# A change to a kernel

A Trainium2 kernel in raw Bass. Each change is traced through the code before it is run; then its result is given, and at the end why.

## The inputs

From the reference program:

~~~python
D_MODEL = 1024
BATCH = 1
SEQ = 512
DEPTH = 2
DEC_BATCH = 8
DEC_SEQ = 1
PAST_LEN = 256
PAGE_SIZE = 128
N_HEADS = 16
HEAD_DIM = D_MODEL // N_HEADS
N_KV = 4
HPG = N_HEADS // N_KV
N_BRANCH = 3
CMP_BLOCK = 32
CMP_HIDDEN = HEAD_DIM
SEL_BLOCK = 64
TOP_N = 16
WINDOW = 512
N_BUCKETS = 32
MAX_EXACT = N_BUCKETS // 2
MAX_DISTANCE = 1024
CONV_W = 3
D_FF = 256 * ((8 * D_MODEL // 3 + 255) // 256)
N_A = DEPTH // 2
N_B = DEPTH - N_A
Q_BLOCK = 32
EPS = 1e-6
kernel_name = 'yoco_shortconv_nsa_decoder_step'
_drawn_inputs = setup_inputs
def setup_inputs(seed: int = 0) -> dict:
    key = jax.random.key(seed)
    ks = iter(jax.random.split(key, 40))
    D = D_MODEL
    def nrm(shape, scale):
        return jax.random.normal(next(ks), shape, jnp.float32) * scale
    n_pages = PAST_LEN // PAGE_SIZE
    n_used = DEC_BATCH * n_pages
    n_pool = n_used + n_used // 4
    win_buf = min(WINDOW, PAST_LEN)
    return {
        'x_prompt': nrm((BATCH, SEQ, D), 1.0),
        'x_sample': nrm((DEC_BATCH, DEC_SEQ, D), 1.0),
        'c_prompt': nrm((BATCH, D), 1.0),
        'c_sample': nrm((DEC_BATCH, D), 1.0),
        'cache_kv': nrm((n_pool, PAGE_SIZE, 4, N_KV, HEAD_DIM), 1.0),
        'cache_win': nrm((DEC_BATCH, win_buf, 2, N_KV, HEAD_DIM), 1.0),
        'state_conv_a': nrm((N_A, DEC_BATCH, CONV_W - 1, D), 1.0),
        'state_ffn_conv': nrm((DEPTH, DEC_BATCH, CONV_W - 1, 2 * D_FF), 1.0),
        'page_table': jax.random.permutation(next(ks), n_pool)[:n_used].reshape(DEC_BATCH, n_pages).astype(jnp.int32),
        'mod_w': nrm((DEPTH, 2, D, 3 * D), 0.5 * D ** -0.5),
        'mod_b': nrm((DEPTH, 2, 3 * D), 0.01),
        'norm_g': 1.0 + nrm((DEPTH, 4, D), 0.05),
        'a_w_in': nrm((N_A, D, 3 * D), D ** -0.5),
        'a_conv_w': nrm((N_A, CONV_W, D), CONV_W ** -0.5),
        'a_conv_b': nrm((N_A, D), 0.01),
        'a_w_out': nrm((N_A, D, D), D ** -0.5),
        'kv_mod_w': nrm((D, 2 * D), 0.5 * D ** -0.5),
        'kv_mod_b': nrm((2 * D,), 0.01),
        'kv_norm_g': 1.0 + nrm((D,), 0.05),
        'w_kv': nrm((D, 6 * N_KV * HEAD_DIM), D ** -0.5),
        'cmp_pe': nrm((2, CMP_BLOCK, HEAD_DIM), 0.1),
        'cmp_w1': nrm((2, CMP_BLOCK * HEAD_DIM, CMP_HIDDEN), (CMP_BLOCK * HEAD_DIM) ** -0.5),
        'cmp_w2': nrm((2, CMP_HIDDEN, HEAD_DIM), CMP_HIDDEN ** -0.5),
        'b_w_qg': nrm((N_B, D, N_HEADS * HEAD_DIM + N_BRANCH * N_HEADS), D ** -0.5),
        'b_w_out': nrm((N_B, N_HEADS * HEAD_DIM, D), (N_HEADS * HEAD_DIM) ** -0.5),
        'rel_bias': nrm((N_BUCKETS, N_HEADS), 0.5),
        'ffn_w_up': nrm((DEPTH, D, 2 * D_FF), D ** -0.5),
        'ffn_conv_w': nrm((DEPTH, CONV_W, 2 * D_FF), CONV_W ** -0.5),
        'ffn_conv_b': nrm((DEPTH, 2 * D_FF), 0.01),
        'ffn_w_down': nrm((DEPTH, D_FF, D), D_FF ** -0.5),
    }
def setup_inputs(seed=0):
    import zlib
    import numpy as np
    out = dict(_drawn_inputs(seed))
    spreads = {}
    factors = {'a_conv_b': 8.0, 'kv_mod_b': 4.819, 'ffn_conv_b': 8.0}
    for name, (base, spread) in spreads.items():
        noise = np.random.default_rng([zlib.crc32(name.encode()), seed]).standard_normal(out[name].shape)
        drawn = base * np.exp(spread * noise) if base else spread * noise
        out[name] = jnp.asarray(drawn.astype(out[name].dtype))
    for name, factor in factors.items():
        out[name] = (out[name] * factor).astype(out[name].dtype)
    return out
~~~

## The kernel

This version passes the check below. Parts that the changes do not touch are left out, as marked.

~~~python
import math
from contextlib import ExitStack
import numpy as np
import concourse.bass as bass
from concourse import mybir
D = 1024
NP = 512
NS = 8
NT = NP + NS
HALF = NT // 2
KT = D // 128
FF = 2816
# ... lines 13 to 27 left out
UNITS = [("mix_in", 24), ("mix_out", 8), ("up00", 22), ("down00", 8), ("up01", 22), ("down01", 8),
         ("kv", 12), ("q", 8), ("attn_out", 8), ("up10", 22), ("down10", 8), ("up11", 22), ("down11", 8)]
# ... lines 30 to 51 left out
def constants():
    ident = np.eye(128, dtype=np.float32)
# ... lines 54 to 74 left out
    return dict(c_ident=ident, c_line=line, c_srow=srow, c_smask=smask, c_rep=rep, c_blk=blk)
def decoder_step(nc, A, O):
# ... lines 77 to 83 left out
    with ctx:
        base = (nc.sbuf_base + 63) // 64 * 64
        at = [base]
        def place(name, shape, dt=f32, offset=None):
            n = int(np.prod(shape[1:])) * 4
            if offset is None:
# ... lines 90 to 97 left out
        h_hi, h_at = place("h_hi", (128, KT, NT), f32r)
        h_lo = keep("h_lo", 128, KT, NT, dt=f32r)
# ... lines 100 to 105 left out
        ident = keep("ident", 128, 128)
# ... lines 107 to 122 left out
        pti = keep("pti", 1, 16, dt=i32)
# ... lines 124 to 137 left out
            def put(name, *shape, dt=f32):
                t, off = place(name, shape, dt, pos[0])
                pos[0] += (int(np.prod(shape[1:])) * 4 + 31) // 32 * 32
                assert pos[0] <= nc.sbuf_usable_end, (name, pos[0])
                return t
            put.pos = pos
            return put
        put = layer(z_at)
# ... lines 146 to 156 left out
        put = layer(h_at)
# ... lines 158 to 161 left out
        put = layer(z_at)
# ... lines 163 to 176 left out
        put = layer(a_at)
# ... lines 178 to 186 left out
        put = layer(g_at)
        wg_hi = put("wg_hi", 128, KT, 48, dt=f32r)
        wg_lo = put("wg_lo", 128, KT, 48, dt=f32r)
        put = layer(n_at)
        Ss = [put(f"Ss{s}", 128, 512) for s in range(2)]
        Pb = [put(f"Pb{s}", 128, 512) for s in range(4)]
        PTb += [put(f"PTb{s}", 128, 512) for s in range(2, 4)]
        assert put.pos[0] <= n_end
        put = layer(n_at + NT * 4)
        hx = put("hx", 128, 2, 80)
        hy = put("hy", 128, 2, 80)
        hz = put("hz", 128, 2, 80)
        per_ = put("per_", 32, 128)
# ... lines 200 to 208 stand in the diff
        line2 = place("line2", (33, 1024), f32, z_at + 4 * (NT + 1536) * 4)[0]
        gT = place("gT", (48, NT), f32, n_at + 2 * NT * 4)[0]
        qT = place("qT", (128, KT, NT), f32, o_at)[0]
        put = layer(a_at)
        vblk = put("vblk", 128, 2, 512)
        cm = put("cm", 128, 64)
        cd = put("cd", 128, 64)
        put = layer(n_at + 6 * NT * 4)
        pcT = [put(f"pcT{s}", 128, 512) for s in range(2)]
        assert put.pos[0] <= n_end
        put = layer(z_at + 16512)
        vld = [put(f"vld{s}", 128, 4, 256) for s in range(4)]
        put = layer(h_at)
# ... lines 222 to 225 left out
        put = layer(n_at + 1216)
# ... lines 227 to 231 left out
        put = layer(z_at + 8320 + 64)
# ... lines 233 to 237 left out
        put = layer(a_at)
        pTm = put("pTm", 128, 4, NS * 128)
        put = layer(z_at)
# ... lines 241 to 244 left out
        pm = [ctx.enter_context(nc.psum_tensor(f"pm{s}", [128, 512], f32))[:, :] for s in range(2)]
        prod = [p[:, PSO:PSO + NT] for p in pu]
        pnb = [pn[:, 0:512], pn[:, 512:1024]]
        def mod_places(q):
# ... lines 249 to 251 left out
            elif k in (0, 1, 3) and c >= 4:
                out, tr = pm[q % 2], pnb[q % 2]
# ... lines 254 to 270 left out
        def turns(e, count, body, first=False):
            if first:
                body(0, True)
            with e.Fori(1 if first else 0, count) as i:
                body(i, False)
        def hold(e, semaphore, value):
            e.wait_ge(semaphore, value)
            e.sem_inc(S["passed"], 1)
        class Chain:
# ... lines 280 to 289 left out
            def turns(self, count, per, body, first=False, last=False):
                if first:
                    body(0, True)
                start, end = 1 if first else 0, count - 1 if last else count
                k0 = self.n
                with self.e.Fori(start, end) as i:
                    self.n, self.off = 0, k0 + (i - start) * per
                    body(i, False)
                    assert self.n == per, (self.n, per)
                self.off, self.n = 0, k0 + (end - start) * per
                if last:
                    body(count - 1, False, True)
        names = """passed consts_in tables_in x_in tr_done tr_taken_a tr_taken_v ones_set tab_set prep_done
            lines_out mod_in_z0 mod_in_z1 mod_in_z2 mod_in_h0 mod_in_h1 mod_in_w0 mod_in_w1 mod_done mod_row mod_t mod_kept
            w_landed0 w_landed1 w_hi_ready w_lo_ready unit_done out_taken
            sq_ready sq_added norm_done rs_ready rms_ready
            t_ready hf_ready hhi_ready hlo_ready x_updated dve_seq
# ... lines 307 to 313 stand in the diff
            S_done S_biased P_ready PT_done PT_kept_a PT_kept_v O_done O_kept cc_ready crep_done crep_kept pair_done
            c_max c_exp c_prob c_tr c_trk vrep_done v_blk c_out c_added
            sk_in0 sk_in1 sk_in2 sk_in3 sk_tr sk_sb q_zero q_set s_sc sn_done sS_bias s_exp s_p sP_tr sP_kept
            p_zero p_set sv_in0 sv_in1 sv_in2 sv_in3 sv_done oR_kept oR_tr oS_done oh_ready olo_ready
            y_tr y_kept y_out0 y_out1 ys_out win_out kvp_out""".split()
        S = {n: sem(n) for n in names}
        w_mod = A["mod_w"].rearrange("l s (k p) n -> (l s) p k n", p=128)
# ... lines 321 to 326 left out
        w_qg = A["b_w_qg"][0].rearrange("(k p) n -> p k n", p=128)
        w_bout = A["b_w_out"][0].rearrange("(g f p d) n -> f d g p n", g=2, f=2, p=4)
        block = ctx.enter_context(nc.Block())
        def w_wait(e, phase, i, s):
            e.wait_ge(S[f"w_landed{s}"], W0[phase] + WI[phase] * (i + 1))
# ... lines 332 to 340 left out
        def _(sp):
            for t, n in ((ident, "c_ident"), (srow, "c_srow"), (smask, "c_smask"), (rep, "c_rep"), (blk, "c_blk"),
# ... lines 343 to 345 left out
            sp.dma_start(pti[:, :], A["page_table"].rearrange("a b -> (a b)").unsqueeze(0)).then_inc(S["consts_in"], 16)
# ... lines 347 to 384 left out
            def weights(phase, i, s, src, first=False):
                if not first:
                    hold(sp, S["w_lo_ready"], UBASE[phase] + 2 * i + s - 1)
                k = KOF[phase]
                sp.dma_start(w_raw[s][:, 0:k, :], src).then_inc(S[f"w_landed{s}"], 16)
            def mix_in_w(i, first, units=range(6)):
                for u in units:
                    part = (1, 2, 0)[u % 3]
                    col = part * D + (2 * i + u // 3) * 128
                    if not (first and u < 2):
                        hold(sp, S["w_lo_ready"], 6 * i + u - 1)
# ... lines 396 to 402 left out
            def out_w(phase, view):
                def body(i, first):
                    for s in range(2):
                        weights(phase, i, s, view[:, :, bass.ds(256 * i + 128 * s, 128)])
                turns(sp, 4, body)
            def up_w(phase, l, hh, between=None):
                def body(i, first):
                    for s in range(2):
                        weights(phase, i, s, w_up[l, :, :, bass.ds((hh * FH + i) * 128 + s * FF, 128)])
                body(0, True)
                if between is not None:
                    between()
                with sp.Fori(1, FH) as i:
                    body(i, False)
            def ffn_w(l, between):
                for hh in range(2):
                    up_w(f"up{l}{hh}", l, hh, between if hh == 0 else None)
# ... lines 420 to 423 left out
                mod_weights(q)
            def mods_ffn0():
                sp.wait_ge(S["unit_done"], UBASE["up00"])
                for q in range(8, 12):
                    mod_weights(q)
            ffn_w(0, mods_ffn0)
            sp.wait_ge(S["unit_done"], UBASE["down01"])
# ... lines 431 to 442 stand in the diff
                for f in range(2):
                    sp.dma_start(w1b[64 * f:64 * f + 64, :, 64 * f:64 * f + 64],
                                 A["cmp_w1"][c].rearrange("(r d) n -> d r n", d=64)).then_inc(S["cmpw_in"], 16)
# ... lines 446 to 457 stand in the diff
                    for q in range(14, 16):
# ... lines 459 to 473 stand in the diff
            sp.wait_ge(S["lines_out"], 16)
            def q_weights(T):
                gp, it = divmod(T, 2)
                for u in range(2):
                    sp.wait_ge(S["w_lo_ready"], UBASE["q"] + 2 * T + u - 1)
                    for f in range(2):
                        col = (8 * gp + 4 * f + 2 * it + u) * 64
                        sp.dma_start(w_raw[u][:, 0:KT, 64 * f:64 * f + 64], w_qg[:, :, col:col + 64])\
# ... lines 482 to 502 left out
            for part, done, ld in (("k", "sk_tr", kld), ("v", "sv_done", vld)):
                kv = 0 if part == "k" else 1
# ... lines 505 to 507 left out
                def cached_rows(i, first):
                    for s in range(4):
                        if not first:
                            hold(sp, S[done], 4 * i + s - 3)
                        for g in range(2):
                            v = sp.value_load(pti[0:1, bass.ds(8 * i + 2 * s + g, 1)], min_val=0, max_val=19)
                            src = A["cache_kv"][bass.ds(v, 1), :, 2 + kv].rearrange("o p g d -> (o p) (g d)")
                            sp.dma_start(ld[s][:, g, :], src).then_inc(S[f"s{part}_in{s}"], 16)
                        src = A["cache_win"][bass.ds(4 * i + s, 1), :, kv].rearrange("o (g p) h d -> (o p) g (h d)", p=128)
                        sp.dma_start(ld[s][:, 2:4, :], src).then_inc(S[f"s{part}_in{s}"], 16)
                turns(sp, 2, cached_rows, first=True)
            sp.wait_ge(S["mod_done"], 22)
            def bout(i, first):
                for s in range(2):
                    hold(sp, S["w_lo_ready"], UBASE["attn_out"] + 2 * i + s - 1)
# ... lines 523 to 526 left out
            turns(sp, 4, bout)
# ... lines 528 to 535 left out
            for i in range(4):
                hold(sp, S["y_kept"], 2 * i + 2)
# ... lines 538 to 544 left out
        def _(pe):
            mm = nc.tensor.matmul
            banks = [pnb[0], pnb[1], pm[0], pm[1]]
            group = [0]
            def tr_group(tiles):
# ... lines 550 to 553 left out
                for src in tiles:
                    k, n = src.shape[0], src.free_size()
                    last = nc.tensor.transpose(banks[t % 4][0:n, col:col + k], src, ident[0:k, 0:k])
# ... lines 557 to 574 left out
            def norm_sum(m):
                for src, name, value in ((sq, "sq_added", 8 * m + 7), (sqt[1], "sq_ready", 8 * m + 8)):
                    pe.wait_ge(S[name], value)
                    for hh in range(2):
                        last = mm(pn[:, PSO + HALF * hh:PSO + HALF * (hh + 1)], ones[:, :], src[:, HALF * hh:HALF * (hh + 1)],
                                  start=(src is sq), stop=(src is not sq))
                        if src is not sq:
# ... lines 582 to 592 left out
            def mod_product(q, tiles=range(KT)):
                where = MODS[q][2]
                use = sum(1 for m in MODS[:q] if m[2] == where)
                pe.wait_ge(S[f"mod_in_{where}"], 16 * (use + 1))
                if q >= 2:
                    pe.wait_ge(S["mod_row"], q - 1)
                for k in tiles:
                    j = k % 4
                    last = mm(mod_places(q)[0][32 * j:32 * j + 32, :], PT[:, R_C + k:R_C + k + 249:8], mw[where][:, k, :],
                              start=(k < 4), stop=(k >= 4))
                if k == KT - 1:
                    last.then_inc(S["mod_done"], 1)
            def mod_transpose(q):
                row, tr = mod_places(q)[1:]
                pe.wait_ge(S["mod_row"], q + 1)
                if q >= 2:
                    pe.wait_ge(S["mod_kept"], q - 1)
                for t in range(4):
                    last = mm(tr[:, NC9 * t:NC9 * t + NC9], row[:, 128 * t:128 * t + 128], sel9[:, :], start=True, stop=True)
                last.then_inc(S["mod_t"], 1)
            def mod_pair(q):
                for step in (mod_product, mod_transpose):
                    step(q)
                    step(q + 1)
            def mod_boundary(q, m, extra=None):
                mod_product(q)
                norm_sum(m)
                mod_product(q + 1)
                mod_transpose(q)
                mod_product(q + 2)
                mod_transpose(q + 1)
                if extra is not None:
                    extra()
                mod_product(q + 3)
                mod_transpose(q + 2)
                norm_tiles(m + 1, range(4))
                mod_transpose(q + 3)
                norm_tiles(m + 1, range(4, KT))
            pe.wait_ge(S["tr_taken_a"], 8)
            pe.wait_ge(S["tr_taken_v"], 7)
            mod_pair(0)
# ... lines 634 to 640 stand in the diff
                    slot = s
                    if not (isinstance(n, int) and n < 2):
                        pe.wait_ge(S["out_taken"], n - 1)
                else:
# ... lines 645 to 652 stand in the diff
                        for h in hs:
                            for c in range(2):
                                last = mm(pu[slot][:, PSO + HALF * c:PSO + HALF * (c + 1)], w[:, k, :],
                                          h[:, k, HALF * c:HALF * (c + 1)],
# ... lines 657 to 667 stand in the diff
            def ffn(l, q):
                gates = MOD_AT[2 * l + 1] + 4
                pe.wait_ge(S["rs_ready"], 4 * l + 3)
                pe.wait_ge(S["s_taken"], 1 + l)
                mod_product(gates)
                mod_product(gates + 1)
                def gate_transposes():
                    mod_transpose(gates)
                    mod_transpose(gates + 1)
                for hh in range(2):
                    if hh == 0:
                        phase(f"up{l}0", h_hi, h_lo, waits=[("hlo_ready", 9 * q + 2)], extra=gate_transposes)
                    else:
                        phase(f"up{l}1", h_hi, h_lo)
                    phase(f"down{l}{hh}", act_hi, act_lo, waits=[("act_lo_done", FH * (2 * l + hh) + 1)])
            def kept_rows(p):
                pe.wait_ge(S["up10_kept"], 44 * (p + 1))
                for k in range(5):
                    bank = pm[0] if k < 4 else pm[1]
                    last = nc.tensor.transpose(bank[0:88, 128 * (k % 4):128 * (k % 4) + 128],
                                               up10[:, 2 * k:2 * k + 2, :].rearrange("p a b -> p (a b)"), ident[:, :])
                last.then_inc(S["s_tr"], 1)
            def mix_in(i, first):
                for u in range(6):
                    unit("mix_in", 3 * i + u // 2, u % 2, h_hi, h_lo, waits=[("hlo_ready", 2)] if first and u == 0 else ())
                    if first and u == 2:
                        mod_pair(4)
            turns(pe, 4, mix_in, first=True)
            phase("mix_out", act_hi, act_lo, waits=[("mix_lo", 1)])
            pe.wait_ge(S["out_taken"], UBASE["up00"])
            pe.wait_ge(S["z10_kept"], KT)
            nc.tensor.transpose(pm[0][0:80, 0:128], z10[:, :, :].rearrange("p a b -> p (a b)"), ident[:, :])\
# ... lines 700 to 702 left out
            pe.wait_ge(S["out_taken"], UBASE["kv"])
            def first_kept_rows():
                pe.wait_ge(S["s_taken"], 1)
                kept_rows(0)
            mod_boundary(12, 3, extra=first_kept_rows)
            def block_bias(first, last):
                for r in range(first, last):
                    x0 = 32 * (r - 15) + 481
                    prev = mm(pm[0][:, 16 * r:16 * r + 16], line2[:, x0:x0 + 128], tabp[:, :], start=True, stop=True)
                if last == 28:
# ... lines 713 to 721 stand in the diff
            ordered = [tiles[2 * KV_SLOTS.index(sl) + g] for sl in range(6) for g in range(2)]
            for s3 in range(3):
                for i in range(4):
                    tr_group([ordered[4 * s3 + k][:, 128 * i:128 * i + 128] for k in range(4)])
            for s3 in range(3):
                t = group[0]
                pe.wait_ge(S["tr_taken_a" if t % 2 == 0 else "tr_taken_v"], (t - 4) // 2 + 1)
                for k in range(4):
                    last = nc.tensor.transpose(banks[t % 4][0:NS, 128 * k:128 * k + 128], ordered[4 * s3 + k][:, NP:NT],
                                               ident[:, :])
                last.then_inc(S["tr_done"], 1)
                group[0] += 1
# ... lines 734 to 751 stand in the diff
                    pe.wait_ge(S["cmp_kept"], 1)
                nc.tensor.transpose(pnb[1][:, 0:32], per_[:, :], ident[0:32, 0:32]).then_inc(S["pe_tr"], 1)
                pe.wait_ge(S["cmpw_in"], 64 * (c + 1))
# ... lines 755 to 767 stand in the diff
            for gp in range(2):
# ... lines 769 to 775 stand in the diff
            for k in range(KT):
                pe.wait_ge(S["hlo_ready"], 9 * 3 + 2 + k)
                for w, hs in ((wg_hi, (h_hi, h_lo)), (wg_lo, (h_hi,))):
                    for h in hs:
                        for c in range(2):
                            last = mm(pu[1][0:48, PSO + HALF * c:PSO + HALF * (c + 1)], w[:, k, :],
                                      h[:, k, HALF * c:HALF * (c + 1)], start=(k == 0 and w is wg_hi and h is h_hi),
                                      stop=(k == KT - 1 and w is wg_lo))
# ... lines 784 to 792 left out
            for P in range(PAIRS):
                if P == 1:
                    pe.wait_ge(S["g_kept"], 1)
                unit("q", P // 2, P % 2, h_hi, h_lo)
                if P == 1:
                    pe.wait_ge(S["g_rt"], 1)
                    for i in range(4):
                        nc.tensor.transpose(pm[0][:, 48 * i:48 * i + 48], gT[:, 128 * i:128 * i + 128], ident[0:48, 0:48])
                    nc.tensor.transpose(pm[0][0:NS, 192:240], gT[:, NP:NT], ident[0:48, 0:48]).then_inc(S["g_tr"], 1)
# ... lines 802 to 816 left out
            def flip(s):
                i = place_of(s)[2]
                for f in range(2):
# ... lines 820 to 822 left out
                    for j in range(i + 1):
                        last = nc.tensor.transpose(pm[f][:, 128 * j:128 * j + 128],
                                                   Pb[2 * (s % 2) + f][:, 128 * j:128 * j + 128], ident[:, :])
# ... lines 826 to 838 left out
            def spread(n):
# ... lines 840 to 842 left out
                for i in range(4):
                    for f in range(2):
                        last = mm(pu[1][64 * f:64 * f + 64, 512 + 128 * i:640 + 128 * i],
                                  cc[n % 2][:, 2 * i + f:2 * i + f + 1].to_broadcast([128, 64]), ident[:, :],
# ... lines 847 to 862 left out
            mod_pair(20)
            kbanks = [pm, [pu[0][:, 0:512], pu[0][:, 512:1024]]]
            s_old, s_new = pu[1][:, 0:512], pu[1][:, 512:1024]
            def key_transposes(b):
# ... lines 867 to 871 left out
                for gp in range(2):
                    for j in range(4):
                        last = nc.tensor.transpose(kbanks[b % 2][gp][:, 128 * j:128 * j + 128],
                                                   kld[b % 4][:, j, 128 * gp:128 * gp + 128], ident[:, :])
# ... lines 876 to 897 left out
            for gp in range(2):
                for i in range(4):
                    last = nc.tensor.transpose(pm[gp][:, 128 * i:128 * i + 128],
                                               sc[:, i, 8 * gp:8 * gp + 8, :].rearrange("p e n -> p (e n)"), ident[:, :])
# ... lines 902 to 911 left out
            for j, c0 in enumerate((0, 128, 264, 392)):
                nc.tensor.transpose(pm[0][:, 128 * j:128 * j + 128], Sa[:, c0:c0 + 128], ident[:, :])
            for j, c0 in enumerate((256, 520)):
                nc.tensor.transpose(pm[1][0:8, 128 * j:128 * j + 128], Sa[:, c0:c0 + 8], ident[:, :])
            nc.tensor.transpose(pm[1][0:64, 256:384], Sa[:, 528:592], ident[:, :]).then_inc(S["sP_tr"], 1)
# ... lines 917 to 928 left out
            for gp in range(2):
                last = nc.tensor.transpose(pm[1][:, 128 * gp:128 * gp + 128], oR[:, 128 * gp:128 * gp + 128], ident[:, :])
            last.then_inc(S["oR_tr"], 1)
            pe.wait_ge(S["olo_ready"], 9)
            phase("attn_out", h_hi, h_lo)
# ... lines 934 to 940 left out
            for n in range(10):
                if n >= 4:
                    pe.wait_ge(S["y_kept"], n - 3)
                for k in range(4):
                    kk = 4 * (n % 2) + k
                    if n < 8:
                        i = n // 2
                        last = nc.tensor.transpose(banks[n % 4][:, 128 * k:128 * k + 128],
                                                   x[:, kk, 128 * i:128 * i + 128], ident[:, :])
                    else:
                        last = nc.tensor.transpose(banks[n % 4][0:NS, 128 * k:128 * k + 128], x[:, kk, NP:NT], ident[:, :])
                last.then_inc(S["y_tr"], 1)
        @block.scalar
        def _(act):
            fn = nc.scalar.activation
            banks = [pnb[0], pnb[1], pm[0], pm[1]]
            def split_hi(phase, i, s, first=False):
                w_wait(act, phase, i, s)
                if not first:
                    act.wait_ge(S["unit_done"], UBASE[phase] + 2 * i + s - 1)
                k = KOF[phase]
                fn(w_hi[s][:, 0:k, :], w_raw[s][:, 0:k, :], ACT.Copy).then_inc(S["w_hi_ready"], 1)
            def rows(first, last):
                for q in range(first, last):
                    out, row, _ = mod_places(q)
                    act.wait_ge(S["mod_done"], q + 1)
                    if q >= 2:
                        act.wait_ge(S["mod_t"], q - 1)
                    fn(row, out, ACT.Copy).then_inc(S["mod_row"], 1)
            def squares(m, waits, between={}):
                for k in range(KT):
                    for name, value in waits(k):
                        act.wait_ge(S[name], value)
                    fn(o[:, k, :], x[:, k, :], ACT.Square).then_inc(S["sq_ready"], 1)
                    if k in between:
                        rows(between[k], between[k] + 1)
# ... lines 977 to 979 left out
            def affine(q, scale, shift, gates=None):
                for k in range(KT + 1):
                    if k < KT:
                        act.wait_ge(S["t_ready"], 8 * q + k + 1)
                        if 8 * q + k >= 3:
                            act.wait_ge(S["hlo_ready"], 9 * ((8 * q + k - 3) // 8) + (8 * q + k - 3) % 8 + 2)
                        fn(hfs[k % 3][:, 0:NP], nt[k % 2][:, 0:NP], ACT.Identity, bias=shift[:, k, 0:1], scale=scale[:, k, 0:1])\
                            .then_inc(S["hf_ready"], 1)
                    if k > 0:
                        act.wait_ge(S["hf_ready"], 8 * q + k)
                        fn(h_hi[:, k - 1, 0:NP], hfs[(k - 1) % 3][:, 0:NP], ACT.Copy).then_inc(S["hhi_ready"], 1)
                    if gates is not None and k in (4, 7):
                        rows(gates + k // 7, gates + k // 7 + 1)
# ... lines 993 to 1011 left out
            rows(0, 2)
            root(0)
            rows(2, 4)
# ... lines 1015 to 1019 left out
            def mix_in(i, first, last_turn=False):
                for u in range(6):
# ... lines 1022 to 1027 left out
                    if first and u == 2:
                        rows(4, 6)
                    if part == 2:
                        hold(act, S["mixed"], j + 1)
# ... lines 1032 to 1042 left out
            act.wait_ge(S["hlo_ready"], 9)
# ... lines 1044 to 1053 left out
            def out_phase(name, m, second=False):
# ... lines 1055 to 1057 left out
                def body(i, first, last_turn=False):
                    for s in range(2):
# ... lines 1060 to 1066 left out
                        elif m is None and name in NEXT:
                            split_hi(NEXT[name], 0, s)
                        if m is not None:
                            act.wait_ge(S["sq_added"], 8 * m + k - 1)
                            hold(act, S["out_taken"], n + 1)
                            fn(sqt[s][:, :], o[:, bass.ds(k, 1), :].rearrange("p a n -> p (a n)"), ACT.Square)\
                                .then_inc(S["sq_ready"], 1)
                    if last_turn and m is not None and name in NEXT:
# ... lines 1075 to 1080 left out
            def up_phase(name, half):
                def body(i, first, last_turn=False):
# ... lines 1083 to 1098 left out
                    hold(act, S["af_ready"], j + 1)
# ... lines 1100 to 1114 left out
            def history_out(l):
# ... lines 1116 to 1118 left out
                fn(st[:, 0:4, :], pm[0][0:88, :].rearrange("p (a c) -> p a c", a=4), ACT.Copy)
                fn(st[:, 4, :], pm[1][0:88, 0:128], ACT.Copy).then_inc(S["s_taken"], 1)
# ... lines 1121 to 1127 left out
            rows(6, 8)
            root(1)
            rows(8, 9)
            squares(2, lambda k: [("x_updated", k + 2)], between={1: 9})
            act.wait_ge(S["s_tr"], 1)
            fn(st_z[:, :], pm[0][0:80, 0:128], ACT.Copy).then_inc(S["s_taken"], 1)
# ... lines 1134 to 1140 left out
            rows(12, 14)
            root(3)
            rows(14, 15)
            squares(4, lambda k: [("x_updated", 9 + k + 2)], between={1: 15})
# ... lines 1145 to 1148 left out
            for c in range(6):
                for s in range(2):
                    m = 2 * c + s
                    act.wait_ge(S["unit_done"], UBASE["kv"] + m + 1)
                    dst = okv[:, m, :] if m < 8 else kT[:, m - 8, :]
                    if m == 8:
                        act.wait_ge(S["hlo_ready"], 27)
                    fn(dst, prod[s], ACT.Copy).then_inc(S["out_taken"], 1)
                    if c < 5:
                        split_hi("kv", c + 1, s)
                    if m == 1:
                        act.wait_ge(S["cb_done"], 1)
                        for i in range(4):
                            last = fn(cb[:, i, :, :].rearrange("p e n -> p n e"),
                                      pm[0][:, 64 * i:64 * i + 256].rearrange("p (n e) -> p n e", e=16)[:, ::-1, :], ACT.Copy)
# ... lines 1164 to 1176 left out
            for c in range(2):
                def page_rows(i, first):
                    for s in range(2):
                        hold(act, S["page_tr"], 8 * c + 2 * i + s + 1)
                        fn(RT[:, :, bass.ds(NP + 512 * i + 256 * s, 256)], pm[s][:, :].rearrange("p (g n) -> p g n", g=2),
                           ACT.Copy).then_inc(S["page_rows"], 1)
                if c == 1:
                    act.wait_ge(S["hid_done"], 1)
                turns(act, 4, page_rows)
                act.wait_ge(S["pe_tr"], c + 1)
                for g in range(2):
                    last = fn(RT[:, g, 2560:2592], pnb[1][:, 0:32], ACT.Copy)
                last.then_inc(S["rt_rest"], 1)
                if c == 0:
                    act.dma_start(O["new_kv_prompt"][0].rearrange("(i p) s g d -> p i (s g d)", p=128), kvt[:, :, 0:1024])\
                       .then_inc(S["kvp_out"], 16)
                    act.dma_start(O["new_win_prompt"][0].rearrange("(i p) s g d -> p i (s g d)", p=128), kvt[:, :, 1024:1536])\
                       .then_inc(S["kvp_out"], 16)
# ... lines 1195 to 1212 stand in the diff
            split_hi("q", 0, 1)
            act.wait_ge(S["g_done"], 1)
            fn(gT[:, :], pu[1][0:48, PSO:PSO + NT], ACT.Exp, scale=-1.0).then_inc(S["g_kept"], 1)
            def queries(P):
                n = UBASE["q"] + P
                act.wait_ge(S["unit_done"], n + 1)
                fn(qT[:, P, :], prod[P % 2], ACT.Copy, scale=-0.125).then_inc(S["out_taken"], 1)
                if P < 6:
# ... lines 1221 to 1226 left out
            fn(gat[:, :, :], pm[0][:, 0:192].rearrange("p (i n) -> p i n", i=4), ACT.Copy).then_inc(S["g_kept"], 1)
            fn(gts[:, :], pm[0][0:NS, 192:240], ACT.Copy).then_inc(S["g_kept"], 1)
# ... lines 1229 to 1243 left out
            def keep_t(s):
# ... lines 1245 to 1248 left out
                fn(PTb[2 * (s % 2)][:, 0:W], pm[0][:, 0:W], ACT.Copy).then_inc(S["PT_kept_a"], 1)
# ... lines 1250 to 1266 left out
            rows(20, 22)
# ... lines 1268 to 1270 left out
            for b in range(NS):
# ... lines 1272 to 1274 left out
                for gp in range(2):
                    last = fn(ksT[b % 2][:, gp, :], (pm[gp], pu[0][:, 512 * gp:512 * gp + 512])[b % 2], ACT.Copy)
                last.then_inc(S["sk_sb"], 1)
            for gp in range(2):
                act.wait_ge(S["c_tr"], gp + 1)
                fn(pcT[gp][:, :], pm[gp], ACT.Copy).then_inc(S["c_trk"], 1)
# ... lines 1281 to 1285 left out
            fn(pTn[0:8, 0:2, :], pm[1][0:8, 0:256].rearrange("p (k r) -> p k r", k=2), ACT.Copy).then_inc(S["sP_kept"], 1)
            fn(pTn[0:64, 2, :], pm[1][0:64, 256:384], ACT.Copy).then_inc(S["sP_kept"], 1)
            act.wait_ge(S["s_sc"], NS)
            for k in range(KT):
                act.wait_ge(S["c_added"], k + 1)
                fn(h_hi[:, k, 0:NP], qT[:, k, 0:NP], ACT.Copy).then_inc(S["oh_ready"], 1)
# ... lines 1292 to 1294 left out
            for gp in range(2):
                for f in range(2):
                    r0 = 128 * gp + 32 * (2 * gp + f)
                    last = fn(oS[64 * f:64 * f + 64, 4 * gp:4 * gp + 4, :].rearrange("p q b -> p (q b)"),
                              pm[1][64 * f:64 * f + 64, r0:r0 + 32], ACT.Copy)
            last.then_inc(S["oS_done"], 1)
            act.wait_ge(S["oS_done"], 1)
            fn(h_hi[:, :, NP:NT], oS[:, :, :], ACT.Copy).then_inc(S["oh_ready"], 1)
            act.wait_ge(S["olo_ready"], 9)
            out_phase("attn_out", 5)
            rows(22, 24)
            root(5)
            rows(24, 25)
            squares(6, lambda k: [("x_updated", 18 + k + 2)], between={1: 25})
# ... lines 1309 to 1325 left out
        def _(dve):
            v = nc.vector
            banks = [pnb[0], pnb[1], pm[0], pm[1]]
# ... lines 1329 to 1340 left out
            v.tensor_reduce(sel9[:, :], ident[:, :].rearrange("p (j r) -> p r j", j=4)[:, 0:NC9, :], AX.X, ALU.add)
# ... lines 1342 to 1370 left out
            def mods(first, last):
                for q in range(first, last):
                    dve.wait_ge(S["mod_t"], q + 1)
                    ft = 24 * MODS[q][0] + 4 * MODS[q][1]
                    v.tensor_tensor(modT[:, ft:ft + 4, :], mod_places(q)[2].rearrange("p (t r) -> p t r", t=4),
                                    wide(PT[:, ft:ft + 4], NC9), ALU.add).then_inc(S["mod_kept"], 1)
# ... lines 1377 to 1385 left out
            def mean(m, during=None):
                if during is not None:
                    mods(during, during + 1)
# ... lines 1389 to 1392 left out
            def modulate(q, scale, shift):
# ... lines 1394 to 1396 left out
                ch.link(v.tensor_copy(h_hi[:, :, NP:NT], ts[:, :, :]))
                v.tensor_tensor(h_lo[:, :, NP:NT], ts[:, :, :], h_hi[:, :, NP:NT].bitcast(f32), ALU.subtract)\
                    .then_inc(S["hlo_ready"], 1)
                for k in range(KT + 2):
# ... lines 1401 to 1404 left out
                    if k > 1:
                        dve.wait_ge(S["hhi_ready"], 8 * q + k - 1)
                        v.tensor_tensor(h_lo[:, k - 2, 0:NP], hfs[(k - 2) % 3][:, 0:NP], h_hi[:, k - 2, 0:NP].bitcast(f32),
                                        ALU.subtract).then_inc(S["hlo_ready"], 1)
            def update(p, gate, kept={}):
# ... lines 1410 to 1412 left out
                for k in range(KT):
# ... lines 1414 to 1416 left out
                    if k in kept:
                        mods(kept[k], kept[k] + 1)
# ... lines 1419 to 1437 left out
            mods(0, 2)
            mean(0)
            mods(2, 4)
# ... lines 1441 to 1445 left out
            def mix(i, first):
                for e in range(2):
# ... lines 1448 to 1461 left out
                    if first and e == 0:
                        dve.wait_ge(S["hlo_ready"], 9)
                        mods(4, 6)
# ... lines 1465 to 1468 left out
            ch.turns(4, 10, mix, first=True)
# ... lines 1470 to 1475 left out
            def ffn_pairs(l, half, half_l):
                gates = MOD_AT[2 * l + 1] + 4
                def body(i, first, last=False):
# ... lines 1479 to 1491 left out
                    if first and half_l == 0:
                        mods(gates, gates + 2)
# ... lines 1494 to 1498 left out
                ch.turns(FH, 6, body, first=(half_l == 0), last=True)
# ... lines 1500 to 1525 left out
            dve.wait_ge(S["w_lo_ready"], UBASE["kv"] + 2)
            for c in range(1, 6):
                for s in range(2):
                    split_lo(UBASE["kv"] + 2 * c + s, s, KT)
            for n in range(15):
                t = 15 + n
                if t % 2 == 0:
                    continue
                dve.wait_ge(S["tr_done"], t + 1)
                if n < 12:
                    dst, src = kvt[:, n % 4, 512 * (n // 4):512 * (n // 4) + 512], banks[t % 4]
                else:
# ... lines 1538 to 1543 stand in the diff
                hid = pn[:, 0:162].rearrange("p (g n) -> p g n", g=2)
                ch.link(v.tensor_copy(hemb[:, :], pn[:, 80:81]))
                ch.link(v.tensor_scalar(hx[:, :, :], hid[:, :, 0:80], hemb[:, 0:1], None, ALU.add))
                ch.link(v.tensor_tensor(hy[:, :, :], hx[:, :, :], hx[:, :, :], ALU.mult))
                ch.link(v.tensor_tensor(hy[:, :, :], hy[:, :, :], hx[:, :, :], ALU.mult))
                v.scalar_tensor_tensor(hy[:, :, :], hy[:, :, :], 0.044715, hx[:, :, :], ALU.mult, ALU.add)\
                    .then_inc(S["hid_lin"], 1)
# ... lines 1551 to 1557 stand in the diff
            norm_scale(2, 20)
            dve.wait_ge(S["page_tr"], 16)
            sh, s_, _ = site(2)
            modulate(3, s_, sh)
            dve.wait_ge(S["g_kept"], 1)
            ch.link(v.tensor_scalar_add(gT[:, :], gT[:, :], 1.0))
            v.reciprocal(gT[:, :], gT[:, :]).then_inc(S["g_rt"], 1)
            dve.wait_ge(S["g_kept"], 3)
# ... lines 1566 to 1582 left out
            def keep_t(s):
# ... lines 1584 to 1587 left out
                v.tensor_copy(PTb[2 * (s % 2) + 1][:, 0:W], pm[1][:, 0:W]).then_inc(S["PT_kept_v"], 1)
# ... lines 1589 to 1628 left out
            rows = sc[:, :, :, :].rearrange("p i e n -> p (i e) n")
            ch.link(v.tensor_reduce(cm[:, :], rows, AX.X, ALU.max))
            ch.link(v.tensor_scalar(cm[:, :], cm[:, :], FLOOR, None, ALU.max))
            v.tensor_tensor(rows, rows, wide(cm[:, :], 16), ALU.subtract).then_inc(S["c_max"], 1)
            sample_queries()
            mods(20, 22)
# ... lines 1635 to 1642 left out
            ch.link(v.tensor_reduce(cd[:, :], rows, AX.X, ALU.add))
# ... lines 1644 to 1651 left out
            v.tensor_tensor(rows, rows, wide(cd[:, :], 16), ALU.mult).then_inc(S["c_prob"], 1)
# ... lines 1653 to 1681 left out
            for b in range(NS):
                last = v.tensor_copy(pTm[:, :, 128 * b + b:128 * b + 128:8],
                                     pm[0][:, :].rearrange("p (j r) -> p j r", j=4)[:, :, b:128:8])
            last.then_inc(S["p_set"], 1)
            for k in range(KT):
                dve.wait_ge(S["oh_ready"], k + 1)
                v.tensor_tensor(h_lo[:, k, 0:NP], qT[:, k, 0:NP], h_hi[:, k, 0:NP].bitcast(f32), ALU.subtract)\
# ... lines 1689 to 1691 left out
            v.tensor_tensor(h_lo[:, :, NP:NT], oS[:, :, :], h_hi[:, :, NP:NT].bitcast(f32), ALU.subtract)\
# ... lines 1693 to 1704 left out
        def _(pool):
            g = nc.gpsimd
            def split_lo(phase, i, s):
                n, k = UBASE[phase] + 2 * i + s, KOF[phase]
# ... lines 1709 to 1776 left out
            pool.wait_ge(S["unit_done"], UBASE["kv"] + 1)
            g.memset(w1b[:, :, :], 0.0)
            g.memset(w2b[:, :, :], 0.0).then_inc(S["w1_zero"], 1)
# ... lines 1780 to 1828 left out
~~~

## The check

Each version is built for the chip and then run in the instruction-level simulator with its race detector on. The run must end, and the outputs must be finite and agree with the reference within bounds. A version can fail by a data race, a semaphore race, a deadlock, NaN or inf, wrong values, a read of memory that it has not written, or a refusal by the build. The simulator fills memory that was never written with NaN and refuses most reads of bytes that still belong to an earlier tile. The race detector takes semaphore waits and drains, with what follows from them, as order. Queue order serves between TensorE's matmuls and transposes, except in the row-tile case below; on another engine it does not order a compute instruction's write after an earlier compute instruction's read, whatever the distance. It also counts as data races, when nothing orders them, two engines on one PSUM bank and 32-partition quadrant, reads included; two matmuls from different row tiles of one tiling mode into one bank and quadrant; and two Pool instructions in which different Q7 cores both read or both write the same 16 partitions, the cores being counted from each operand's start partition. A wait on an engine's compute instruction covers its earlier compute instructions. Most reads of SBUF or PSUM bytes last written under another tensor's name are refused, padding included.

## Change 1, to the kernel above

~~~diff
--- before.py
+++ after.py
@@ -200,9 +200,10 @@
         put = layer(h_at)
         RT = put("RT", 128, 2, 2592)
         mrow = [put(f"mrow{s}", 128, 512) for s in range(2)]
+        pgb = [put(f"pgc{s}", 128, 2, 256) for s in range(4, 8)]
         assert put.pos[0] <= h_at + 2 * KT * NT * 4
         put = layer(n_at + 3 * NT * 4 + KT * 48 * 4)
-        pgc = [put(f"pgc{s}", 128, 2, 256) for s in range(4)]
+        pgc = [put(f"pgc{s}", 128, 2, 256) for s in range(4)] + pgb
         assert put.pos[0] <= n_end
         okv = place("okv", (128, KT, NT), f32, o_at)[0]
         wg_raw = place("wg_raw", (128, KT, 48), f32, n_at + 3 * NT * 4)[0]
@@ -307,7 +308,7 @@
             z_made mixed mix_hi mix_lo z10_kept ub_zero
             conv_done silu_done af_ready act_hi_done act_lo_done up10_kept
             s_tr s_taken s_out
-            pe_in cmpw_in pages_in0 pages_in1 pages_in2 pages_in3
+            pe_in cmpw_in pages_in0 pages_in1 pages_in2 pages_in3 pages_in4 pages_in5 pages_in6 pages_in7
             w1_zero page_tr page_rows rt_rest hid_done hid_act hid_lin hid_tanh cmp_done cmp_kept pe_tr line_in
             cb_done cb_kept gate_w_in wg_hi_s wg_lo_s g_done g_tr g_kept g_sent g_back g_rt
             H_in0 H_in1 H_in2 H_in3 q_in_sb c_sc c_sub
@@ -431,12 +432,11 @@
             for q in range(12, 14):
                 mod_weights(q)
             def cached_part(c, i):
-                for s in range(4):
-                    n = 8 * c + 4 * i + s
-                    if n >= 4:
-                        hold(sp, S["page_tr"], n - 3)
+                for s in range(4 * i, 4 * i + 4):
+                    if c == 1:
+                        sp.wait_ge(S["page_tr"], s + 1)
                     for g in range(2):
-                        v = sp.value_load(pti[0:1, 8 * i + 2 * s + g:8 * i + 2 * s + g + 1], min_val=0, max_val=19)
+                        v = sp.value_load(pti[0:1, 2 * s + g:2 * s + g + 1], min_val=0, max_val=19)
                         src = A["cache_kv"][bass.ds(v, 1), :, c].rearrange("o p g d -> (o p) (g d)")
                         sp.dma_start(pgc[s][:, g, :], src).then_inc(S[f"pages_in{s}"], 16)
             def cmp_weights(c):
@@ -446,12 +446,6 @@
                     sp.dma_start(w2b[64 * f:64 * f + 64, c, 64 * f:64 * f + 64], A["cmp_w2"][c]).then_inc(S["cmpw_in"], 16)
                     sp.dma_start(per_[:, 64 * f:64 * f + 64], A["cmp_pe"][c]).then_inc(S["pe_in"], 16)
             for c, slot in enumerate(KV_SLOTS):
-                if c == 3:
-                    sp.wait_ge(S["hlo_ready"], 27)
-                    cached_part(0, 0)
-                    sp.wait_ge(S["w1_zero"], 1)
-                    cmp_weights(0)
-                    sp.dma_start(wg_raw[:, :, :], w_qg[:, :, 1024:1072]).then_inc(S["gate_w_in"], 16)
                 if c == 1:
                     sp.wait_ge(S["unit_done"], UBASE["kv"])
                     sp.dma_start(line2[:, :], A["c_line"]).then_inc(S["line_in"], 16)
@@ -459,15 +453,20 @@
                         mod_weights(q)
                 for s in range(2):
                     weights("kv", c, s, w_kv[:, :, 256 * slot + 128 * s:256 * slot + 128 * s + 128])
+                sp.wait_ge(S["hlo_ready"], 27)
+                cached_part(0, 0)
+                sp.wait_ge(S["w1_zero"], 1)
+                cmp_weights(0)
+                sp.dma_start(wg_raw[:, :, :], w_qg[:, :, 1024:1072]).then_inc(S["gate_w_in"], 16)
             sp.wait_ge(S["unit_done"], UBASE["q"])
+            cached_part(0, 1)
             mod_weights(16)
             mod_weights(17)
-            cached_part(0, 1)
             cached_part(1, 0)
+            cached_part(1, 1)
             sp.wait_ge(S["hid_done"], 1)
-            sp.wait_ge(S["cmp_done"], 1)
+            sp.wait_ge(S["pe_tr"], 1)
             cmp_weights(1)
-            cached_part(1, 1)
             mod_weights(18)
             mod_weights(19)
             sp.wait_ge(S["mod_done"], 20)
@@ -634,7 +633,7 @@
             pe.wait_ge(S["ones_set"], 1)
             norm_tiles(0, range(KT))
             mod_pair(2)
-            def unit(phase, i, s, hi, lo, slot=None, waits=(), between=None):
+            def unit(phase, i, s, hi, lo, slot=None, waits=()):
                 n = UBASE[phase] + 2 * i + s
                 pe.wait_ge(S["w_lo_ready"], n + 1)
                 if slot is None:
@@ -645,8 +644,6 @@
                     pe.wait_ge(S["out_taken"], n)
                 kk = KOF[phase]
                 for k in range(kk):
-                    if between is not None:
-                        between(k)
                     for name, value in waits:
                         pe.wait_ge(S[name], value + k)
                     for w, hs in ((w_hi[s], (hi, lo)), (w_lo[s], (hi,))):
@@ -657,11 +654,10 @@
                                           start=(k == 0 and w is w_hi[s] and h is hi),
                                           stop=(k == kk - 1 and w is w_lo[s]))
                 last.then_inc(S["unit_done"], 1)
-            def phase(name, hi, lo, waits=(), extra=None, between=None):
+            def phase(name, hi, lo, waits=(), extra=None):
                 def body(i, first):
                     for u in range(2):
-                        unit(name, i, u, hi, lo, waits=waits if first and u == 0 else (),
-                             between=between if first and u == 0 else None)
+                        unit(name, i, u, hi, lo, waits=waits if first and u == 0 else ())
                     if first and extra is not None:
                         extra()
                 turns(pe, dict(UNITS)[name] // 2, body, first=True)
@@ -713,9 +709,8 @@
                     prev.then_inc(S["cb_done"], 1)
             pe.wait_ge(S["s_taken"], 2)
             pe.wait_ge(S["line_in"], 16)
-            block_bias(0, 12)
-            phase("kv", h_hi, h_lo, waits=[("hlo_ready", 9 * 2 + 2)],
-                  between=lambda k: block_bias(12 + 2 * k, 14 + 2 * k))
+            block_bias(0, 28)
+            phase("kv", h_hi, h_lo, waits=[("hlo_ready", 9 * 2 + 2)])
             pe.wait_ge(S["out_taken"], UBASE["q"])
             pe.wait_ge(S["cb_kept"], 1)
             tiles = [okv[:, m, :] for m in range(8)] + [kT[:, m, :] for m in range(4)]
@@ -734,18 +729,15 @@
             pe.wait_ge(S["tr_taken_a"], 15)
             pe.wait_ge(S["tr_taken_v"], 15)
             def cached_pages(c):
-                def page(i, first):
-                    for s in range(4):
-                        n = 8 * c + 4 * i + s
-                        pe.wait_ge(S[f"pages_in{s}"], 64 * c + 32 * (i + 1))
-                        if not (c == 0 and first and s < 2):
-                            pe.wait_ge(S["page_rows"], n - 1)
-                        for gp in range(2):
-                            for g in range(2):
-                                last = nc.tensor.transpose(pm[s % 2][:, 256 * gp + 128 * g:256 * gp + 128 * g + 128],
-                                                           pgc[s][:, g, 128 * gp:128 * gp + 128], ident[:, :])
-                        last.then_inc(S["page_tr"], 1)
-                turns(pe, 2, page, first=(c == 0))
+                for n in range(8 * c, 8 * c + 8):
+                    pe.wait_ge(S[f"pages_in{n % 8}"], 32 * (c + 1))
+                    if n >= 2:
+                        pe.wait_ge(S["page_rows"], n - 1)
+                    for gp in range(2):
+                        for g in range(2):
+                            last = nc.tensor.transpose(pm[n % 2][:, 256 * gp + 128 * g:256 * gp + 128 * g + 128],
+                                                       pgc[n % 8][:, g, 128 * gp:128 * gp + 128], ident[:, :])
+                    last.then_inc(S["page_tr"], 1)
             def hidden(c):
                 pe.wait_ge(S["pe_in"], 32 * (c + 1))
                 if c == 1:
@@ -755,13 +747,18 @@
                 pe.wait_ge(S["rt_rest"], 3 * (c + 1))
                 pe.wait_ge(S["page_rows"], 8 * (c + 1))
                 for r in range(32):
+                    if c == 1 and r == 16:
+                        mod_pair(18)
                     last = mm(pn[:, 0:162], w1b[:, r, :], RT[:, :, r:2592:32], start=(r == 0), stop=(r == 31))
                 last.then_inc(S["hid_done"], 1)
             cached_pages(0)
             hidden(0)
+            mod_product(16)
+            mod_product(17)
             pe.wait_ge(S["hid_act"], 1)
             mm(pnb[1][:, 0:160], w2b[:, 0, :], hx[:, :, :], start=True, stop=True).then_inc(S["cmp_done"], 1)
-            mod_pair(16)
+            mod_transpose(16)
+            mod_transpose(17)
             cached_pages(1)
             hidden(1)
             pe.wait_ge(S["hid_act"], 2)
@@ -769,7 +766,6 @@
                 mm(pnb[1][0:16, 128 * gp:128 * gp + 128], hx[:, gp, 0:16], w2b[:, 1, :], start=True, stop=True)
                 last = mm(pnb[0][0:64, 128 * gp:128 * gp + 128], hx[:, gp, 16:80], w2b[:, 1, :], start=True, stop=True)
             last.then_inc(S["cmp_done"], 1)
-            mod_pair(18)
             pe.wait_ge(S["cmp_kept"], 2)
             pe.wait_ge(S["wg_lo_s"], 1)
             pe.wait_ge(S["mod_kept"], 20)
@@ -1195,18 +1191,17 @@
                     act.dma_start(O["new_kv_sample"].rearrange("b o s g d -> (b o) (s g d)"), kvs[:, 0:1024]).then_inc(S["kvp_out"], 16)
                     act.dma_start(O["new_win_sample"][:, PAST - 1].rearrange("b s g d -> b (s g d)"), kvs[:, 1024:1536])\
                        .then_inc(S["kvp_out"], 16)
+                rows(16 + 2 * c, 18 + 2 * c)
                 act.wait_ge(S["hid_lin"], c + 1)
                 fn(hz[:, :, :], hy[:, :, :], ACT.Tanh, scale=math.sqrt(2.0 / math.pi)).then_inc(S["hid_tanh"], 1)
                 act.wait_ge(S["cmp_done"], c + 1)
                 if c == 0:
                     fn(kcT[:, :, :], pnb[1][:, 0:160].rearrange("p (g n) -> p g n", g=2), ACT.Copy).then_inc(S["cmp_kept"], 1)
-                    rows(16, 18)
                 else:
                     fn(vcp[:, :], pnb[1][0:16, 0:256], ACT.Copy)
                     fn(vcs[:, :], pnb[0][0:64, 0:256], ACT.Copy).then_inc(S["cmp_kept"], 1)
                     act.wait_ge(S["gate_w_in"], 16)
                     fn(wg_hi[:, :, :], wg_raw[:, :, :], ACT.Copy).then_inc(S["wg_hi_s"], 1)
-                    rows(18, 20)
             sh, s_, _ = site(2)
             affine(3, s_, sh)
             split_hi("q", 0, 0)
@@ -1538,6 +1533,8 @@
                     dst, src = kvs[:, 512 * (n - 12):512 * (n - 12) + 512], banks[t % 4][0:NS, :]
                 v.tensor_copy(dst, src).then_inc(S["tr_taken_v"], 1)
             for c in range(2):
+                if c == 1:
+                    mods(18, 20)
                 dve.wait_ge(S["hid_done"], c + 1)
                 if c == 1:
                     dve.wait_ge(S["cmp_done"], 1)
@@ -1551,7 +1548,8 @@
                 dve.wait_ge(S["hid_tanh"], c + 1)
                 ch.link(v.tensor_scalar(hz[:, :, :], hz[:, :, :], 1.0, 0.5, ALU.add, ALU.mult))
                 v.tensor_tensor(hx[:, :, :], hx[:, :, :], hz[:, :, :], ALU.mult).then_inc(S["hid_act"], 1)
-                mods(*((16, 18), (18, 20))[c])
+                if c == 0:
+                    mods(16, 18)
             dve.wait_ge(S["cb_kept"], 1)
             dve.wait_ge(S["wg_hi_s"], 1)
             v.tensor_tensor(wg_lo[:, :, :], wg_raw[:, :, :], wg_hi[:, :, :].bitcast(f32), ALU.subtract).then_inc(S["wg_lo_s"], 1)
~~~

### Trace

1. The hunks, in order.
 - a: adds `pgb`, four [128,2,256] tiles after `RT` and `mrow` at `h_at`; `pgc` becomes eight slots.
 - b: adds semaphores `pages_in4` to `pages_in7`.
 - c: `cached_part(c, i)` now fills slots 4i to 4i+3, with a `page_tr` wait only for c == 1.
 - d: in the SP queue's kv loop, removes the block under `if c == 3:` (wait `hlo_ready` 27, `cached_part(0, 0)`, wait `w1_zero`, `cmp_weights(0)`, `wg_raw` load).
 - e: puts that block after the `weights("kv", ...)` loop; then reorders `cached_part`, `mod_weights` 16 and 17 and the waits before `cmp_weights(1)`, where `cmp_done` becomes `pe_tr`.
 - f: drops `between` from `unit` and `phase`; `block_bias(0, 28)` runs whole before the kv phase.
 - g: `cached_pages` is unrolled over eight slots; `page_rows` waits from n = 2.
 - h: mod products 16 and 17 go after `hidden(0)`, `mod_pair(18)` goes inside `hidden(1)` at r == 16.
 - i: the scalar queue's `rows(16 + 2c, 18 + 2c)` moves before `hid_lin`; the vector queue's `mods(18, 20)` moves before the second `hid_done` wait.

2. Hunk a, space. `RT` takes 2·2592·4 = 20736 bytes, the two `mrow` take 4096, and `pgb` takes 4·2·256·4 = 8192. The sum is 33024. The assertion allows 2·KT·NT·4 = 2·8·520·4 = 33280. It holds with 256 bytes to spare.

3. Hunk a, lifetime. `pgb` lies over `h_hi`/`h_lo`. Its only writer is `cached_part(c, 1)`, first called after `sp.wait_ge(S["unit_done"], UBASE["q"])`, when all kv products have read `h_hi` and `h_lo`. The overlay's start closes on that wait.

4. Hunks b, c and g, counts for one pass. Slot s gets two DMAs of 16 per value of c, so 32 for c = 0 and 64 for c = 1; PE waits `32 * (c + 1)`. Before refilling slot s for c = 1, SP waits `page_tr` ≥ s+1, which is the transpose of page s. These counts agree, provided each `cached_part` runs once.

5. Hunks d and e: how often does the moved block run? `for c, slot in enumerate(KV_SLOTS):` stands at 12 columns. Its body, `if c == 1:` and `for s in range(2):`, stands at 16. The added `sp.wait_ge(S["hlo_ready"], 27)` and the four lines after it also stand at 16, while `sp.wait_ge(S["unit_done"], UBASE["q"])` stands at 12. The block therefore belongs to the loop body and has no condition: it runs for c = 0, 1, ..., 5, where it had run only at c = 3.

6. First trip, c = 0. SP issues the weights for the two kv units 0 and 1, then stops at `hlo_ready` ≥ 27. Each modulation contributes nine increments (one for the sample columns and eight for the k tiles), so 27 means that the third, kv's modulation, has finished. What does that need?

7. On PE, before kv, stands `mod_boundary(12, 3, extra=first_kept_rows)`. It calls `mod_product(12)`, `norm_sum(3)`, `mod_product(13)`, `mod_transpose(12)`, `mod_product(14)`. `mod_product(14)` waits for `mod_in_{where}` at `16 * (use + 1)`, counting earlier uses of the same place, so it needs the load for q = 14.

8. Who issues that load? SP issues q = 12 and 13 by `for q in range(12, 14)` before the loop. Then `for q in range(14, 16): mod_weights(q)` stands under `if c == 1:`. With SP stopped at the end of c = 0, the trip c = 1 has not begun. PE then stops at `mod_product(14)`.

9. Does `hlo_ready` reach 27 without PE? After `mod_product(14)` the boundary still has to issue `mod_transpose(13)`, the product of 15, the transposes of 14 and 15, and `norm_tiles(4, ...)`. `kv_mod_w` has 2·1024 columns, which is four groups of 512, q = 12 to 15, the kv shift and scale. The scalar queue goes through `rows(12, 14)`, `root(3)`, `rows(14, 15)` and `squares(4, ..., between={1: 15})`; `rows` waits `mod_done` ≥ q+1, so q = 14 needs `mod_done` ≥ 15, which PE cannot give. The kv affine comes after that on the same queue, so `hhi_ready` does not advance, and the vector queue's tile increments of `hlo_ready` wait on `hhi_ready`. The count stays below 27.

10. A second cycle tests the finding independently of step 9's left-out lines. If `hlo_ready` did pass, SP at c = 0 would next meet `sp.wait_ge(S["w1_zero"], 1)`. That increment follows `pool.wait_ge(S["unit_done"], UBASE["kv"] + 1)`, the first kv unit. PE reaches that unit only after `pe.wait_ge(S["line_in"], 16)`, and the printed issue of `line_in` is the `line2` DMA, again under `if c == 1:`. So SP waits for Pool, Pool for PE, and PE for an SP instruction behind the wait. In the code before, both prerequisites were issued at c = 1 and the block came at c = 3, which is why it could finish.

11. Were both cycles absent, the five repeat trips would also break step 4: `pages_in0` would reach 32·6 and `gate_w_in` 96, with refills of `pgc` unguarded for c = 0. None of that is reached.

12. Hunk f. All 28 bias products into `pm[0]` come before the kv units, which write `pu`, behind `s_taken` ≥ 2 and `line_in`. This is only an order change on PE, whose matmuls the Trainium skill says complete in program order. No fault.

13. Hunk e, the replaced wait. `cmp_weights(1)` rewrites `w1b`, whose reads end with `hid_done` 1, `per_`, whose read ends with `pe_tr` 1, and `w2b[:, 1]`, which is apart from the `w2b[:, 0]` that `cmp_done` covered. It closes.

14. Hunks h and i. Products 16 and 17 need loads that SP issues after `cached_part(0, 1)`, and 18 and 19 loads after `cmp_weights(1)`, both before PE's need. Scalar and vector queues take those rows in the same order. Whether the transposes of 18 and 19 stay out of the bank of the open group `pn[:, 0:162]` depends on `mod_places`, whose lines are partly left out; it is not decided here and comes later in time.

15. Forecast. The earliest fault is the block in the loop body without its `c == 3` guard. It is certain on every schedule: SP at c = 0 waits on `hlo_ready` 27, PE waits for the q = 14 weights, and these are behind SP's wait. No access made before that point is new and unordered, so the run should end in a deadlock.

Verdict before the run: it deadlocks (chance of passing: 3 in 100).

### Result

The version deadlocked.

~~~text
DeadlockException: Deadlock detected!
simulate(): machine quiescent with 19 timeline(s) still parked — deadlock:
  core 0 I-12310: parked on SemWait { wait: SyncWait { sync_type: semaphore, id: 120, ant_name: Some("mod_t"), wait_mode: sem_ge_imm, wait_value: Some(14), wait_reg: None }, receive_overhead_ns: 7 }
  core 0 I-14151: parked on SemWait { wait: SyncWait { sync_type: semaphore, id: 126, ant_name: Some("unit_done"), wait_mode: sem_ge_imm, wait_value: Some(93), wait_reg: None }, receive_overhead_ns: 35 }
[cut]
~~~

## Trying a fix

Steps 5 to 9 found it. The message's `mod_t` 14 is the count given by `mod_transpose(13)`, which PE issues only after the blocked `mod_product(14)`; `unit_done` 93 is the first kv unit, `UBASE["kv"]` 92 plus 1. Dedenting runs the moved block once, after the loop.

~~~diff
--- before.py
+++ after.py
@@ -454,9 +454,9 @@
                 for s in range(2):
                     weights("kv", c, s, w_kv[:, :, 256 * slot + 128 * s:256 * slot + 128 * s + 128])
-                sp.wait_ge(S["hlo_ready"], 27)
-                cached_part(0, 0)
-                sp.wait_ge(S["w1_zero"], 1)
-                cmp_weights(0)
-                sp.dma_start(wg_raw[:, :, :], w_qg[:, :, 1024:1072]).then_inc(S["gate_w_in"], 16)
+            sp.wait_ge(S["hlo_ready"], 27)
+            cached_part(0, 0)
+            sp.wait_ge(S["w1_zero"], 1)
+            cmp_weights(0)
+            sp.dma_start(wg_raw[:, :, :], w_qg[:, :, 1024:1072]).then_inc(S["gate_w_in"], 16)
             sp.wait_ge(S["unit_done"], UBASE["q"])
             cached_part(0, 1)
~~~

The loads of 14 and 15, `line2` and all kv weights are then issued before the wait for 27. Each `pages_in` count returns to 32 and 64, `gate_w_in` to 16. PE needs these pages and weights only after kv, so no new cycle closes. The remaining risk is what the deadlock hid: `mod_pair(18)` inside the open group of `hidden(1)`, whose banks rest on left-out lines, and the waits in `mod_weights`. Chance of passing: 84 in 100.

The patched version passed the check.

The run confirms that issuing the block once, after the loop, ends the deadlock; the patched version was not run on a chip. It cures the fault and leaves the rest of the change in place, though no run tested any other hunk alone. The block's loads are now queued behind all kv weights; an `if c == 3:` guard inside the loop is another place to mend, which would queue them ahead of the weights of c = 4 and 5.

## Why change 1 failed

The rule comes from the code: a queue does not pass its own unsatisfied wait, so whatever that wait needs from the same queue, directly or through other queues, has to be issued ahead of it. Before the change `if c == 3:` protected these lines, since the c = 1 loads stood ahead of them. A chip would be harmed too: the Trainium skill's page on debugging hangs names unsatisfiable semaphore waits as a cause of a hang.

The trace in hindsight. Steps 5 to 9 decided it: the indentation, the count of 27, and the `q` = 14 load behind SP's wait.

Step 10's second cycle, through `w1_zero` and `line_in`, and step 11's repeat trips were never reached in the failing run, and the patched version has neither.

Step 3 rested partly on left-out lines, the placement of the mod weights in the `h_at` region. Step 9 used scalar and vector lines left out in part, and step 14 left `mod_places` open. The patched version keeps the hunks of steps 3 and 14 and passes, which settles those two doubts for the simulator only; for step 9 the message bears out the stop.

To carry over. When a block of waits and loads is moved out of an `if` in a loop that feeds one queue, check the indentation it lands at, and for its first trip check that everything its waits need from that queue, directly or through other queues, is issued ahead of it.
